# A change to a kernel

A Trainium2 kernel in raw Bass. Each change is traced through the code before it is run; then its result is given, and at the end why.

## The inputs

From the reference program:

~~~python
D_MODEL = 2048
BATCH = 1
SEQ = 512
DEPTH = 1
N_MIXERS = 4
N_SWA = (DEPTH + 3) // N_MIXERS
N_RWKV = (DEPTH + 2) // N_MIXERS
N_MLSTM = (DEPTH + 1) // N_MIXERS
N_FOX = DEPTH // N_MIXERS
SWA_HEAD_DIM = 64
SWA_HEADS = D_MODEL // SWA_HEAD_DIM
SWA_KV_HEADS = SWA_HEADS // 8
SWA_GROUP = SWA_HEADS // SWA_KV_HEADS
SWA_WIDTH = SWA_HEADS * SWA_HEAD_DIM
SWA_KV_WIDTH = SWA_KV_HEADS * SWA_HEAD_DIM
SWA_IN = 2 * SWA_WIDTH + 2 * SWA_KV_WIDTH
SWA_WINDOW = 128
SWA_BLOCK = 128
REL_BUCKETS = 32
REL_MAX_DIST = 128
RWKV_HEAD_DIM = 64
RWKV_HEADS = D_MODEL // RWKV_HEAD_DIM
RWKV_DECAY_LORA = 96
RWKV_AAA_LORA = 96
RWKV_N_MIX = 6
MLSTM_HEADS = 8
MLSTM_V_DIM = D_MODEL // MLSTM_HEADS
MLSTM_QK_DIM = MLSTM_V_DIM // 2
MLSTM_QK_WIDTH = MLSTM_HEADS * MLSTM_QK_DIM
MLSTM_V_WIDTH = MLSTM_HEADS * MLSTM_V_DIM
MLSTM_IN = 2 * MLSTM_QK_WIDTH + 3 * MLSTM_V_WIDTH + 2 * MLSTM_HEADS
MLSTM_CHUNK = 128
FOX_HEAD_DIM = 64
FOX_HEADS = D_MODEL // FOX_HEAD_DIM
FOX_BLOCK = 128
def setup_inputs(seed=0):
    out = dict(first_inputs(seed))
    for name, value in second_inputs(seed + 1).items():
        if name != "x":
            out[name + "_2"] = value
    return out
def setup_inputs(seed=0):
    import zlib
    import numpy as np
    out = dict(_drawn_inputs(seed))
    spreads = {}
    factors = {'swa_norm': 4.766,
     'swa_q_gain': 8.0,
     'swa_k_gain': 8.0,
     'swa_sinks': 8.0,
     'attn_norm_w_2': 4.489,
     'diff_subln_w_2': 7.967,
     'mla_q_norm_w_2': 8.0,
     'mla_kv_norm_w_2': 8.0,
     'final_norm_w_2': 2.865}
    for name, (base, spread) in spreads.items():
        noise = np.random.default_rng([zlib.crc32(name.encode()), seed]).standard_normal(out[name].shape)
        drawn = base * np.exp(spread * noise) if base else spread * noise
        out[name] = __import__('jax').numpy.asarray(drawn.astype(out[name].dtype))
    for name, factor in factors.items():
        out[name] = (out[name] * factor).astype(out[name].dtype)
    return out
~~~

## The kernel

This version passes the check below. Parts that the changes do not touch are left out, as marked.

~~~python
from contextlib import ExitStack
import math
import numpy as np
import concourse.bass as bass
from concourse import mybir
F32 = mybir.dt.float32
F32R = mybir.dt.float32r
ALU = mybir.AluOpType
ACT = mybir.ActivationFunctionType
AX = mybir.AxisListType
P = 128
D = 2048
S = 512
NT = S // P
KC = D // P
CW = 512
# ... lines 17 to 19 left out
HD = 64
KVH = 4
GROUP = 8
# ... lines 23 to 26 left out
X_AT = [0, 128, 256, 512, 1024, 1536, 2048]
# ... lines 28 to 30 left out
KEYS = S + META
HEADS = 8
QKD = 64
VD = 128
# ... lines 35 to 45 left out
H1 = [8, 9, 10, 11, 4, 5, 6, 7]
H2 = [12, 13, 14, 15, 0, 1, 2, 3]
HALF = S // 2
EARLY_WL = 8
# ... lines 50 to 82 left out
def build(nc, a, out):
    with ExitStack() as ctx:
# ... lines 85 to 97 left out
        def sem(name):
            return ctx.enter_context(nc.semaphore(name))
        setA_hi, SETA = place("setA_hi", [P, KC, S], F32R)
        setA_lo = sb("setA_lo", [P, KC, S], F32R)
        setB_hi, B_HI = place("setB_hi", [P, KC, S], F32R)
# ... lines 103 to 210 left out
        wl_hi = over("wl_hi", [P, 8, CW], SETA, F32R)
        wl_lo = over("wl_lo", [P, 8, CW], SETA + 16384, F32R)
        wl_raw = over("wl_raw", [P, 8, CW], SETA + 16384)
# ... lines 214 to 220 left out
        h2 = over("h2", [P, 3, NT, CW], MISC)
        acc = [ctx.enter_context(nc.psum_tensor(f"acc{t}", [P, CW], F32)) for t in range(NT)]
        sc2 = ctx.enter_context(nc.psum_tensor("sc2", [P, 2 * CW], F32))
        sc = [sc2[:, 0:CW], sc2[:, CW:2 * CW]]
        turn = [ctx.enter_context(nc.psum_tensor(f"turn{t}", [P, CW], F32)) for t in range(2)]
        o_ps = turn[1]
        x1_d = nc.dram_tensor("x1_d", (S, D), F32).ap()
        kv_d = nc.dram_tensor("kv_d", (KEYS, D), F32).ap()
        qa_d = nc.dram_tensor("qa_d", (S, HEADS * VD), F32).ap()
# ... lines 230 to 235 stand in the diff
        s_raw_2nd = [sem(f"s_raw_2nd{i}") for i in range(2)]
        s_hi, s_lo, s_used = sem("s_hi"), sem("s_lo"), sem("s_used")
        s_acc, s_evac = sem("s_acc"), sem("s_evac")
        s_turned, s_turn_hi, s_turn_lo = sem("s_turned"), sem("s_turn_hi"), sem("s_turn_lo")
        s_x = [sem(f"s_x_in{j}") for j in range(len(X_AT) - 1)]
        s_small, s_ident = sem("s_small"), sem("s_ident")
        s_half, s_rel = sem("s_half"), sem("s_rel")
        s_row_ps, s_row, s_row_d = sem("s_row_ps"), sem("s_row"), sem("s_row_d")
        s_bias = sem("s_bias")
        s_var, s_root = sem("s_var"), sem("s_root")
        ROOT_X, ROOT_K, ROOT_Q, ROOT_M, ROOT_2, ROOT_KV, ROOT_CQ, ROOT_O, ROOT_3 = 1, 2, 3, 11, 12, 13, 14, 15, 17
        s_d = sem("s_d")
        s_kn, s_qn, s_kdup = sem("s_kn"), sem("s_qn"), sem("s_kdup")
        s_qturn, s_qhi, s_qT = sem("s_qturn"), sem("s_qhi"), sem("s_qT")
        s_score, s_m, s_p = sem("s_score"), sem("s_m"), sem("s_p")
        s_tr, s_pT, s_pv, s_o = sem("s_tr"), sem("s_pT"), sem("s_pv"), sem("s_o")
        s_silu, s_og = sem("s_silu"), sem("s_og")
        s_xin, s_x1, s_x1d, s_gain_c = sem("s_xin"), sem("s_x1"), sem("s_x1d"), sem("s_gain_c")
        s_small2, s_out = sem("s_small2"), sem("s_out")
        s_meta_in, s_mturn, s_metaF, s_metaH, s_metaT = (sem("s_" + n) for n in ("meta_in", "mturn", "metaF", "metaH", "metaT"))
        s_meta, s_mtmp, s_mevac, s_mstage, s_mst = (sem("s_" + n) for n in ("meta", "mtmp", "mevac", "mstage", "mst"))
        s_kpe, s_kpe_ps, s_kpeT, s_ckvm = sem("s_kpe"), sem("s_kpe_ps"), sem("s_kpeT"), sem("s_ckvm")
        s_short = [sem(f"s_short{i}") for i in range(2)]
        s_st, s_gld, s_zero = sem("s_st"), sem("s_gld"), sem("s_zero")
        s_lam, s_alibi, s_fin_w, s_x1in, s_h2, s_fin = (sem("s_" + n) for n in ("lam", "alibi", "fin_w", "x1in", "h2", "fin"))
        s_qp_hi = sem("s_qp_hi")
        s_km_in, s_km_ps, s_km = sem("s_km_in"), sem("s_km_ps"), sem("s_km")
# ... lines 263 to 269 stand in the diff
            def __init__(self, kind):
                self.mla = kind == "mla"
                self.comps = 1 if self.mla else 2
                self.batches = 3 if self.mla else 2
                self.turn_after, self.values_after = (3, 5) if self.mla else (4, 6)
                self.ld_qk = [sem(f"s_{kind}_ld_qk{i}") for i in range(2)]
                self.ld_v = [sem(f"s_{kind}_ld_v{i}") for i in range(2)]
                (self.rope, self.full, self.free, self.score, self.m, self.p, self.w, self.pv, self.o, self.slope) = (
                    sem(f"s_{kind}_{n}") for n in ("rope", "full", "free", "score", "m", "p", "w", "pv", "o", "slope"))
# ... lines 279 to 287 left out
        Q_BASE, UQ, UKV = 324, 304, 316
        WB = Q_BASE + 7 * KC
        FIRST, SECOND = 32, 24
        F_LAST = WB + FIRST + SECOND
        def w_at(f):
            n = f - F_LAST
            if n < 0 or EARLY_WL <= n < EARLY_WL + 4:
                return w_hi[:, f % 4], w_lo[:, f % 4]
            if n < EARLY_WL:
                return wl_hi[:, n], wl_lo[:, n]
# ... lines 298 to 305 stand in the diff
            return wl_raw[:, n] if n < EARLY_WL else w_raw[:, 1 if n < 12 else 0, n % 4]
        last_bank = [acc[2], acc[3], turn[0], turn[1]]
        def unit_time(u):
            return 12 + 3 * u
        def turn_time(A, head, b):
            if head == 0:
# ... lines 312 to 320 left out
        def _(sp):
            w_in = a["swa_w_in"].rearrange("(q k p) c -> p q k c", p=P, k=4)
            w_out = a["swa_w_out"].rearrange("(q k p) c -> p q k c", p=P, k=4)
            def small(dst, src):
                sp.dma_start(dst, src).then_inc(s_small, 16)
            def load_chunk(w, col, q0, quads=(0, 1, 2, 3), odd=0):
                for q, rows in enumerate(quads):
                    sp.wait_ge(s_lo, 4 * (q0 + q) + 4)
                    sp.dma_start(w_raw[:, (q + odd) % 2], w[:, rows, :, col:col + CW]).then_inc(s_raw[(q + odd) % 2], 16)
            def load_x(j):
                cols = slice(X_AT[j], X_AT[j + 1])
                sp.dma_start(x_nat[:, :, cols], x2.rearrange("(t p) c -> p t c", p=P)[:, :, cols]).then_inc(s_x[j], 16)
            load_x(0)
            load_x(1)
            sp.dma_start(w_raw[:, 0, 1:4], w_in[:, 0, 1:4, 2048:2048 + CW]).then_inc(s_raw[0], 16)
# ... lines 336 to 351 left out
            for i in range(4):
                load_chunk(w_out, i * CW, i * 4 + 36)
            for dst, name in ((gain_cq, "mla_q_norm_w"), (gain_ckv, "mla_kv_norm_w"), (cos, "cos"), (sin, "sin"),
                              (cos_m, "cos_m"), (sin_m, "sin_m"), (slopes, "slopes")):
                sp.dma_start(dst[:] if name not in ("cos", "sin") else dst[:].rearrange("p t d -> p (t d)"),
                             a[name]).then_inc(s_small2, 16)
            sp.dma_start(subln[:], a["diff_subln_w"].partition_broadcast(P)).then_inc(s_small2, 16)
            sp.wait_ge(s_row_d, 16)
            sp.dma_start(mask[:], a["mask"]).then_inc(s_small2, 16)
            w_in2 = a["w_in"].rearrange("(q k p) c -> p q k c", p=P, k=4)
            w_out2 = a["w_out"].rearrange("(q k p) c -> p q k c", p=P, k=4)
# ... lines 363 to 368 left out
            for j in range(3):
                q = 76 + j
                sp.wait_ge(s_lo, 4 * q + 4)
                sp.dma_start(w_raw[:, q % 2], w_uq[:, :, j * CW:(j + 1) * CW]).then_inc(s_raw[q % 2], 16)
            for j in range(2):
                q = 79 + j
                sp.wait_ge(s_lo, 4 * q + 4)
                sp.dma_start(w_raw[:, q % 2, 0:2], w_ukv[:, :, 2 * j * CW:(2 * j + 1) * CW]).then_inc(s_raw[q % 2], 16)
                sp.dma_start(w_raw[:, q % 2, 2:4], w_ukv[:, :, (2 * j + 1) * CW:(2 * j + 2) * CW]).then_inc(s_raw_2nd[j], 16)
# ... lines 378 to 383 left out
            load_chunk(w_out2, 0, 105, quads=[k // 4 for k in ORDER[::4]], odd=1)
            w_rows = a["w_out"].rearrange("(k p) (c w) -> k p c w", p=P, w=CW)
            for w in range(16):
                if w < 2:
                    sp.wait_ge(s_lo, 4 * w + 440)
# ... lines 389 to 400 stand in the diff
                    sp.dma_start(wl_raw[:, n:n + 4], w_out2[:, ORDER[n] // 4, :, 3 * CW:D]).then_inc(s_wl, 16)
            for n in (8, 12):
                sp.wait_ge(s_wlo, FIRST + (21 if n == 8 else 24))
                sp.dma_start(w_raw[:, 1 if n == 8 else 0], w_out2[:, ORDER[n] // 4, :, 3 * CW:D]).then_inc(s_raw[1 if n == 8 else 0], 16)
            for t in range(NT):
                rows = out[t * P:(t + 1) * P, :].rearrange("p (c w) -> p c w", c=4)
                first = 0 if t < NT - 1 else 2
                sp.wait_ge(s_fin, 2 * t + 1)
                sp.dma_start(rows[:, first:3], h2[:, first:3, t]).then_inc(s_out, 16)
                sp.wait_ge(s_fin, 2 * t + 2)
                sp.dma_start(rows[:, 3], h2_last[:, t]).then_inc(s_out, 16)
            sp.wait_ge(s_out, 16 * (2 * NT + 1))
        @block.tensor
        def _(pe):
            mm = nc.tensor.matmul
            def project(n, c, k, t, hi, lo, cols=CW, K=KC, kc=None):
                if t == 0:
                    pe.wait_ge(s_lo, n + 8 + 1)
                if k == 0:
                    pe.wait_ge(s_evac, 4 * c + t + 1)
                rows = slice(t * P, (t + 1) * P)
                kc = k if kc is None else kc
                wh, wl = (w[:, 0:cols] for w in w_at(n))
                mm(acc[t][:, 0:cols], hi[:, kc, rows], wh, start=(k == 0), stop=False)
                mm(acc[t][:, 0:cols], hi[:, kc, rows], wl, start=False, stop=False)
                last = mm(acc[t][:, 0:cols], lo[:, kc, rows], wh, start=False, stop=(k == K - 1))
                if t == NT - 1:
                    last.then_inc(s_used, 1)
                elif k == K - 1:
                    last.then_inc(s_acc, 1)
            def project_meta(n, m, k, lhs, cols=CW, K=KC, slot=None):
# ... lines 432 to 434 left out
                mm(sc[0][0:FULL, 0:cols], lhs[:, k], w_hi[:, slot, 0:cols], start=(k == 0), stop=False)
                last = mm(sc[0][0:FULL, 0:cols], lhs[:, k], w_lo[:, slot, 0:cols], start=False, stop=(k == K - 1))
# ... lines 437 to 636 left out
            def scores2(A, i, u, comp):
# ... lines 638 to 643 left out
                q = slice(j * P, (j + 1) * P)
                rows = slice(0, P) if A.mla else slice(comp * QKD, (comp + 1) * QKD)
                start = score_at(A, u, comp)
                cuts = [0, width(j)] if j < NT - 1 else [0, BANK_CUT, width(j)]
                for first, end in zip(cuts, cuts[1:]):
                    keys = slice(first, end)
                    dst = sc2[:, start + keys.start:start + keys.stop]
                    last = mm(dst, qnT[rows, buf, q], knT[rows, buf, keys], start=True, stop=not A.mla)
# ... lines 652 to 655 left out
            def turn_p2(A, i, u):
# ... lines 657 to 660 left out
                src = p2[:, u % 2, 0, KEYS - width(j):]
                nc.tensor.transpose(turn[1][0:META, P:2 * P], src[:, 0:META], ident[:])
                for b in range(j + 1):
                    last = nc.tensor.transpose(turn[0][:, b * P:(b + 1) * P], src[:, META + b * P:META + (b + 1) * P], ident[:])
# ... lines 665 to 715 left out
            def gate_turn(b, f, og, src=stage):
                if f == 0:
                    pe.wait_ge(s_og, og)
                turn4(b + f, f % 2, [src[:, t, f * P:(f + 1) * P] for t in range(NT)])
            for k in range(KC):
                for t in range(NT):
                    project(Q_BASE + 4 * KC + k, 30, k, t, setA_hi, setA_lo)
                if 5 <= k < 9:
                    gate_turn(54, k - 5, 5)
                if 9 <= k < 13:
                    gate_turn(58, k - 9, 6, gate_0)
            for k in range(KC):
                for t in range(NT):
                    project(Q_BASE + 5 * KC + k, 31, k, t, setA_hi, setA_lo)
                if 9 <= k < 13:
# ... lines 731 to 738 stand in the diff
                    project(Q_BASE + 6 * KC + k, 32, k, t, setB_hi, setB_lo, kc=ORDER[k])
            def product(p, i, hi, lo, dst, start, stop):
                wh, wl = w_at(WB + p)
                mm(dst, hi, wh, start=start, stop=False)
                mm(dst, hi, wl, start=False, stop=False)
                last = mm(dst, lo, wh, start=False, stop=stop)
                if i == 1:
                    last.then_inc(s_used, 1)
                elif stop:
                    last.then_inc(s_prod, 1)
            pe.wait_ge(s_s, 4)
            for m in range(8):
                for j in range(4):
                    p = 4 * m + j
                    pe.wait_ge(s_wlo, p + 1)
                    for i in range(2):
                        top, low = slice(i * P, (i + 1) * P), slice(HALF + i * P, HALF + (i + 1) * P)
                        if j == 0:
                            product(p, i, setB_hi[:, H1[m], top], setB_lo[:, H1[m], top], turn[i][:], m == 0, m == 7)
                        elif j == 1:
                            product(p, i, sx_hi[:, 1, m, top], sx_lo[:, 1, m, top], sc[i], m == 0, m == 7)
                        elif j == 2:
                            if m == 0:
                                pe.wait_ge(s_evac, 4 * 33 + i + 1)
                            product(p, i, sx_hi[:, 0, m, top], sx_lo[:, 0, m, top], acc[i][:], m == 0, m == 7)
                        else:
                            if m == 0:
                                pe.wait_ge(s_evac, 4 * 33 + 2 + i + 1)
                            product(p, i, setB_hi[:, H2[m], low], setB_lo[:, H2[m], low], acc[2 + i][:], m == 0, m == 7)
            for m in range(8):
                for j in range(3):
                    p = FIRST + 3 * m + j
                    pe.wait_ge(s_wlo, p + 1)
                    for i in range(2):
                        top = slice(i * P, (i + 1) * P)
                        if j == 0:
                            if m == 0:
                                pe.wait_ge(s_v, i + 1)
                            product(p, i, setB_hi[:, H2[m], top], setB_lo[:, H2[m], top], turn[i][:], m == 0, m == 7)
                        elif j == 1:
                            product(p, i, sy_hi[:, 0, m, top], sy_lo[:, 0, m, top], sc[i], m == 0, m == 7)
                        else:
                            if m == 0:
                                pe.wait_ge(s_w, i + 1)
                            product(p, i, sy_hi[:, 1, m, top], sy_lo[:, 1, m, top], acc[i][:], m == 0, m == 7)
            def project_last(n, t):
                rows, bank = slice(t * P, (t + 1) * P), last_bank[t]
                if n == 0:
                    if t < 2:
# ... lines 788 to 795 stand in the diff
                last = mm(bank[:], setB_lo[:, ORDER[n], rows], wh, start=False, stop=(n == KC - 1))
                if n == KC - 1:
                    last.then_inc(s_lastacc, 1)
            for n in range(KC):
                for t in range(2):
                    project_last(n, t)
# ... lines 802 to 805 left out
        def _(act):
            def split_hi(n0, i, k):
                f = n0 + k + AHEAD
                if f + i * KC >= WB:
                    group_hi(f + i * KC - WB)
# ... lines 811 to 813 left out
                    act.wait_ge(s_raw[q % 2], i * 32 + 16 * (q // 2 + 1))
                    if f in (UKV, UKV + 4):
                        act.wait_ge(s_raw_2nd[(f - UKV) // 4], 16)
                act.wait_ge(s_used, i * KC + f + 1)
                nc.scalar.activation(w_hi[:, f % 4], w_raw[:, q % 2, f % 4], ACT.Copy).then_inc(s_hi, 1)
            def group_hi(p):
# ... lines 820 to 829 stand in the diff
                if n < EARLY_WL:
                    act.wait_ge(s_wl, 16 * (n // 4 + 1))
# ... lines 832 to 838 stand in the diff
                    if t < NT - 1:
                        act.wait_ge(s_acc, 3 * c + t + 1)
                    else:
                        act.wait_ge(s_used, end + 4)
                    nc.scalar.activation(dst[:, t, 0:cols], acc[t][:, 0:cols], ACT.Copy,
                                         scale=scale[:, t:t + 1] if scale is not None else 1.0).then_inc(s_evac, 1)
            def evacuate_meta(m, cols=CW):
                act.wait_ge(s_meta, m + 1)
                nc.scalar.activation(tmp_m[:, 0:cols], sc[0][32:32 + META, 0:cols], ACT.Copy).then_inc(s_mtmp, 1)
            def stored(chunk):
                act.wait_ge(s_short[chunk % 2], 16 * ((chunk - 18) // 2 + 1))
            def store(c, dst, col, m=None, src=stage, signal=s_st):
                cols = slice(col, col + CW)
                act.wait_ge(s_evac, 4 * c + 8)
                act.dma_start(dst[0:S, :].rearrange("(t p) c -> p t c", p=P)[:, :, cols], src[:]).then_inc(signal, 16)
                if m is not None:
                    cols = slice(col, col + CW)
                    act.wait_ge(s_mstage, m + 1)
                    act.dma_start(dst[S:KEYS, cols], stage_m[:]).then_inc(s_mst, 16)
            def turn_hi(b, bank, dst, gain):
                act.wait_ge(s_turned, b + 1)
                nc.scalar.activation(dst, turn[bank][:], ACT.Copy, scale=gain).then_inc(s_turn_hi, 1)
# ... lines 861 to 866 left out
            nc.scalar.activation(warmed[:], ident[:, 0:1], ACT.Copy)
            act.wait_ge(s_w0, 16)
            nc.scalar.activation(w_hi[:, 0], w_raw[:, 0, 0], ACT.Copy).then_inc(s_hi, 1)
            act.wait_ge(s_gain_in, 16)
            turn_hi(0, 0, setA_hi[:, 0], gain_in[:, 0:1])
            act.wait_ge(s_raw[0], 16)
            for f in range(1, AHEAD):
                nc.scalar.activation(w_hi[:, f], w_raw[:, 0, f], ACT.Copy).then_inc(s_hi, 1)
            for k in range(KC):
                if k + 1 < KC:
                    turn_hi(k + 1, (k + 1) % 2, setA_hi[:, k + 1], gain_in[:, k + 1:k + 2])
# ... lines 878 to 881 left out
            nc.scalar.activation(bias_row[:], sc[0][0:32, 0:BIAS_W], ACT.Copy).then_inc(s_row, 1)
# ... lines 883 to 896 left out
            def keep_pT(g, u):
                act.wait_ge(s_tr, g * UNITS + u + 1 + EARLY)
                act.wait_ge(s_pv, g * UNITS + u + 1)
                nc.scalar.activation(pT[:, u % 2].rearrange("p a q -> p (a q)"), turn[0][:], ACT.Copy).then_inc(s_pT, 1)
            def keep_qT(g, b):
                act.wait_ge(s_qturn, g * 5 + b + 1)
                if b == 0:
                    nc.scalar.activation(kT_hi[:], turn[1][:], ACT.Copy).then_inc(s_qhi, 1)
                    return
                for h in range(2):
                    rows = slice(h * HD, (h + 1) * HD)
                    last = nc.scalar.activation(head_T(b, h)[rows], turn[(b + 1) % 2][rows], ACT.Copy)
                last.then_inc(s_qhi, 1)
            for g in range(4):
                for H in range(32):
                    if H == 1:
                        act.wait_ge(s_row_d, 16)
                        act.wait_ge(s_o, g * UNITS + 1)
                        flat, heads = row_d.rearrange("h q m -> h (q m)"), slice(g * GROUP, (g + 1) * GROUP)
# ... lines 916 to 930 left out
            for i in range(3):
                for k in range(KC):
# ... lines 933 to 935 left out
                    if 5 <= k < 9:
                        turn_hi(i * 4 + (16 + k - 5), (k - 5) % 2, setB_hi[:, bass.ds(i * 4 + (k - 5), 1)].rearrange("p o s -> p (o s)"), 1.0)
                evacuate(i + 6, r_x)
            def load_residual(c):
# ... lines 940 to 943 left out
                cols = slice(c * CW, (c + 1) * CW)
                act.dma_start(x_in[:], a["x"].rearrange("(t p) c -> p t c", p=P)[:, :, cols]).then_inc(s_xin, 16)
            def store_x1(c):
                cols = slice(c * CW, (c + 1) * CW)
                act.wait_ge(s_x1, c + 1)
                act.dma_start(x1_d.rearrange("(t p) c -> p t c", p=P)[:, :, cols], stage[:]).then_inc(s_x1d, 16)
# ... lines 950 to 952 left out
            for k in range(KC):
# ... lines 954 to 963 left out
                if k == 14:
                    act.wait_ge(s_metaF, 1)
                    nc.scalar.activation(metaT[:, :, 0:META], meta_f[:], ACT.Copy).then_inc(s_metaH, 1)
# ... lines 967 to 1029 left out
            for c in range(3):
                for k in range(4):
                    split_hi(UQ + 4 * c, 0, k)
                    if k == 0:
                        if c == 0:
                            store(18, kv_d, 3 * CW, 4, signal=s_short[0])
                        else:
                            store(18 + c, qb_d, (c - 1) * CW, src=stages[(c - 1) % 2], signal=s_short[c % 2])
                stored(max(18, 17 + c))
                evacuate(19 + c, r_cq, end=UQ + 4 * c + 4, dst=stages[c % 2])
            for c in range(4):
                for k in range(2):
                    split_hi(UKV + 2 * c, 0, k)
                    if k == 0:
                        if c == 0:
                            store(21, qb_d, 2 * CW, src=stages[0], signal=s_short[1])
                        else:
                            store(21 + c, kvb_d, (c - 1) * CW, 4 + c, src=stages[c % 2], signal=s_short[(21 + c) % 2])
# ... lines 1048 to 1051 left out
            def keep_head(A, i, head, b):
# ... lines 1053 to 1056 left out
                if b == 0:
                    last = nc.scalar.activation(qnT[:, buf], turn[0][:], ACT.Copy, scale=scale)
                elif b < A.batches - 1:
                    nc.scalar.activation(qpT[ROPE:P, buf], turn[0][ROPE:P, :], ACT.Copy, scale=scale).then_inc(s_qp_hi, 1)
                    return
                else:
                    nc.scalar.activation(knT[:, buf, META:KEYS], turn[0][:], ACT.Copy)
                    meta = turn[1][:, 0:META] if A.mla else diff_kmT[:, (4 * i + head) * META:(4 * i + head + 1) * META]
                    last = nc.scalar.activation(knT[:, buf, 0:META], meta, ACT.Copy)
# ... lines 1066 to 1071 left out
            def keep_pT2(A, i, u):
# ... lines 1073 to 1076 left out
                nc.scalar.activation(pT2[:, u % 2, 0:n], turn[0][:, 0:n], ACT.Copy)
                nc.scalar.activation(pTm[0:META, u % 2], turn[1][0:META, P:2 * P], ACT.Copy).then_inc(A.free, 1)
# ... lines 1079 to 1105 left out
            nc.scalar.activation(diff_kmT[:], turn[1][:, 0:HEADS * META], ACT.Copy).then_inc(s_km, 1)
# ... lines 1107 to 1109 left out
            def gate_sigmoid2(src=stage):
                nc.scalar.activation(work[:], src[:], ACT.Sigmoid).then_inc(s_silu, 1)
            act.wait_ge(DIFF.pv, 2 * NU + EARLY)
            act.dma_start(gate_0[:], gate_d.rearrange("(t p) c -> p t c", p=P)).then_inc(s_gld, 16)
            for k in range(KC):
# ... lines 1115 to 1122 left out
                if 5 <= k < 9:
                    turn_hi(54 + k - 5, (k - 5) % 2, setB_hi[:, 12 + k - 5], 1.0)
                if 9 <= k < 13:
                    turn_hi(58 + k - 9, (k - 9) % 2, setB_hi[:, 8 + k - 9], 1.0)
            evacuate(30, r_2, end=Q_BASE + 5 * KC)
            for k in range(KC):
                split_hi(Q_BASE + 5 * KC, 0, k)
                if k == 0:
                    act.wait_ge(s_evac, 4 * 30 + 8)
                    act.wait_ge(s_sf, 1)
                    gate_sigmoid2()
                if 9 <= k < 13:
                    turn_hi(62 + k - 9, (k - 9) % 2, setB_hi[:, k - 9], 1.0)
            evacuate(31, r_2, end=Q_BASE + 6 * KC)
            def load_x1(c):
                cols = slice(c * CW, (c + 1) * CW)
                act.dma_start(h2[:, c], x1_d.rearrange("(t p) c -> p t c", p=P)[:, :, cols]).then_inc(s_x1in, 16)
            def split_s(b):
                act.wait_ge(s_sf, b + 1)
                pairs = slice(4 * b, 4 * b + 4)
                nc.scalar.activation(sx_hi[:, :, pairs], sf[:, 0:2], ACT.Copy).then_inc(s_shi, 1)
                nc.scalar.activation(sy_hi[:, :, pairs], sf[:, 2:4], ACT.Copy).then_inc(s_shi, 1)
            def square(n, src, total):
                if n >= NT:
                    act.wait_ge(s_sq, n - NT + 1)
                nc.scalar.activation(x_in[:, n % NT], src, ACT.Square, accum_out=total).then_inc(s_sq, 1)
            for k in range(KC):
                split_hi(Q_BASE + 6 * KC, 0, k)
                if k == 0:
                    act.wait_ge(s_evac, 4 * 31 + 8)
                    gate_sigmoid2()
# ... lines 1154 to 1166 stand in the diff
            group_hi(AHEAD)
            act.wait_ge(s_used, WB + 4)
# ... lines 1169 to 1174 stand in the diff
                        square(t, h2[:, 0, t], ss_h[:, t, 0:1])
            for p in range(FIRST, FIRST + SECOND):
                group_hi(p)
                if p == FIRST:
                    for i in range(2):
                        if i == 0:
                            act.wait_ge(s_prod, 1)
                        else:
                            act.wait_ge(s_used, WB + FIRST - 4 + 5)
                        nc.scalar.activation(c_p[:, i], turn[i][:], ACT.Copy).then_inc(s_p1, 1)
                if (p - FIRST) % 3 == 2 and 3 <= (p - FIRST) // 3 < 7:
                    n = 2 * ((p - FIRST) // 3 - 3)
                    last_hi(n)
                    last_hi(n + 1)
            for n in range(EARLY_WL, KC):
                last_hi(n)
                if n == EARLY_WL:
                    act.wait_ge(s_used, F_LAST + 4)
                    act.dma_start(w_final[:], a["final_norm_w"].partition_broadcast(P)).then_inc(s_fin_w, 16)
                    act.dma_start(h2_last[:], x1_d.rearrange("(t p) c -> p t c", p=P)[:, :, 3 * CW:D]).then_inc(s_x1last, 16)
            for n, (c, t) in enumerate(((1, 0), (1, 1), (2, 2), (2, 3), (1, 2), (1, 3), (2, 0), (2, 1))):
                act.wait_ge(s_h2, n + 2)
                square(4 + n, h2[:, c, t], ss_h[:, t, c:c + 1])
# ... lines 1198 to 1202 left out
            nc.scalar.activation(h2[:, 0:2, last], h2[:, 0:2, last], ACT.Copy, scale=r_3[:, last:NT]).then_inc(s_fin_last, 1)
            act.wait_ge(s_fin_last, 1)
            act.dma_start(out[last * P:S, :].rearrange("p (c w) -> p c w", c=4)[:, 0:2], h2[:, 0:2, last]).then_inc(s_out, 16)
        @block.gpsimd
        def _(pool):
            def split_lo(n0, i, k):
                f = n0 + k + AHEAD
                if f + i * KC >= WB:
                    return
                pool.wait_ge(s_hi, i * KC + f + 1)
                hi, lo = w_at(f + i * KC)
                nc.gpsimd.tensor_tensor(lo, w_raw[:, (f // 4) % 2, f % 4], hi.bitcast(F32), ALU.subtract).then_inc(s_lo, 1)
            def root(dst, src, n, count, rows=P):
                pool.wait_ge(s_var, count)
                nc.gpsimd.tensor_tensor(dst, src, half[0:rows, 0:n], ALU.pow).then_inc(s_root, 1)
            pool.sem_inc(s_lo, 8)
# ... lines 1219 to 1223 left out
            for f in range(AHEAD):
                pool.wait_ge(s_hi, f + 1)
                nc.gpsimd.tensor_tensor(w_lo[:, f], w_raw[:, 0, f], w_hi[:, f].bitcast(F32), ALU.subtract).then_inc(s_lo, 1)
# ... lines 1227 to 1234 left out
            for g in range(4):
                for H in range(32):
                    if H % 2 == 0:
                        split_lo(2 * KC, g, H // 2)
                    if H in (1, 2):
                        cols = slice(16 * (H - 1), 16 * H)
                        root(r_q[:, cols], ss_q[:, cols], 16, g * 2 + (ROOT_Q + H - 1))
            for i in range(3):
                for k in range(KC):
                    split_lo(6 * KC, i, k)
            for k in range(KC):
                split_lo(9 * KC, 0, k)
                if k == 8:
                    root(r_m[:], ss_m[:], 1, ROOT_M, META)
# ... lines 1249 to 1254 stand in the diff
                    if c == 13 and k == 9:
                        root(r_2[:], ss_1[:], NT, ROOT_2)
                    if c == 14 and k == 3:
# ... lines 1258 to 1266 stand in the diff
                buf = head % 2
                if not (A.mla and i == 0 and head < 2):
                    B, n, last = before(A, i, head)
                    pool.wait_ge(B.free, n * (4 * B.batches + NU) + (turned_by[B][last] + 1))
                q, k = (QB, 2 * VD) if A.mla else (VD, VD)
                qd, kd = (qb_d, kvb_d) if A.mla else (qa_d, kv_d)
                head += 4 * i
                pool.dma_start(nat_q[:, buf, :, 0:q], by_rows(qd, slice(head * q, (head + 1) * q))).then_inc(A.ld_qk[buf], 16)
                keys = slice(head * k, head * k + VD)
# ... lines 1276 to 1278 left out
            def load_v(A, i, head):
# ... lines 1280 to 1284 left out
                cols = slice(at_, at_ + VD)
                pool.dma_start(nat_v[:, buf], by_rows(kd, cols)).then_inc(A.ld_v[buf], 16)
                pool.dma_start(natm_v[0:META, buf], kd[S:KEYS, cols]).then_inc(A.ld_v[buf], 16)
# ... lines 1288 to 1342 left out
            attend_loads(DIFF, 1, Q_BASE + 2 * KC, None)
            for c in range(3):
                for k in range(KC):
                    split_lo(Q_BASE + 4 * KC, c, k)
                    if (c, k) == (0, 15):
# ... lines 1348 to 1355 stand in the diff
                root(r_3[:, t:t + 1], ss_2[:, t:t + 1], 1, ROOT_3 + t)
        @block.vector
        def _(dve):
            V = nc.vector
            def turn_lo(b, bank, dst, hi, gain):
                dve.wait_ge(s_turn_hi, b + 1)
                V.scalar_tensor_tensor(dst, turn[bank][:], gain, hi.bitcast(F32), ALU.mult, ALU.subtract).then_inc(s_turn_lo, 1)
# ... lines 1363 to 1403 left out
            def low_qT(g, b):
                dve.wait_ge(s_qhi, g * 5 + b + 1)
                if b == 0:
                    V.tensor_tensor(kT_lo[:], turn[1][:], kT_hi[:].bitcast(F32), ALU.subtract).then_inc(s_qT, 1)
                    return
                for h in range(2):
                    rows, rest = slice(h * HD, (h + 1) * HD), slice((1 - h) * HD, (2 - h) * HD)
                    last = V.tensor_tensor(head_T(b, h)[rest], turn[(b + 1) % 2][rows], head_T(b, h)[rows].bitcast(F32), ALU.subtract)
                last.then_inc(s_qT, 1)
            def soften(g, u):
# ... lines 1414 to 1424 left out
                V.tensor_tensor(sink_d[:, u % 2], negm[:, u % 2], sink_p[:, u % 2], ALU.subtract).then_inc(s_m, 1)
# ... lines 1426 to 1437 left out
            for g in range(4):
                link.base, link.n = g * BODY + start, 0
                for H in range(32):
                    if H == 0:
# ... lines 1442 to 1446 left out
                        for pair in ((0, 1), (2, 3)):
                            cols = slice(GROUP * pair[0], GROUP * (pair[1] + 1))
# ... lines 1449 to 1454 left out
                            V.tensor_scalar(ss_q[:, cols], ss_q[:, cols], 1.0 / HD, EPS, ALU.mult, ALU.add).then_inc(s_var, 1)
# ... lines 1456 to 1499 left out
            V.tensor_tensor(metaT[:, :, 32:32 + META], meta_f[:], metaT[:, :, 0:META].bitcast(F32),
                            ALU.subtract).then_inc(s_metaT, 1)
# ... lines 1502 to 1526 left out
            def keep_meta(m, r, cols=CW, stores=0):
                dve.wait_ge(s_mtmp, m + 1)
                V.tensor_tensor(sum_m[:, 0:cols], sc[0][0:META, 0:cols], tmp_m[:, 0:cols], ALU.add).then_inc(s_mevac, 1)
                dve.wait_ge(s_mevac, m + 2)
                dve.wait_ge(s_mst, stores * 16)
                V.tensor_scalar(stage_m[:, 0:cols], sum_m[:, 0:cols], r, None, ALU.mult).then_inc(s_mstage, 1)
# ... lines 1533 to 1615 left out
            def attend_body(A, i):
                for Q in range(4 * KC):
# ... lines 1618 to 1623 left out
                    for head in range(4):
# ... lines 1625 to 1630 left out
                        if A.mla and Q == turn_time(A, head, 1):
                            dve.wait_ge(s_qp_hi, i * 4 + (head + 1))
                            V.scalar_tensor_tensor(qpT[0:ROPE, head % 2], turn[0][ROPE:P, :], B_SCALE,
                                                   qpT[ROPE:P, head % 2].bitcast(F32), ALU.mult, ALU.subtract).then_inc(MLA.free, 1)
# ... lines 1635 to 1659 left out
            def gated_lo(b, kc):
                for f in range(4):
                    turn_lo(b + f, f % 2, setB_lo[:, kc + f], setB_hi[:, kc + f], 1.0)
            def gated_lo_sums(b, kc, other):
                dve.wait_ge(s_turn_lo, other + EARLY)
                first = 12 if kc == 8 else 0
                after(dve, V.tensor_tensor(turned_b[:], setB_hi[:, first:first + 4].bitcast(F32),
                                           setB_lo[:, first:first + 4].bitcast(F32), ALU.add))
                for f in range(4):
# ... lines 1669 to 1672 left out
                    after(dve, V.tensor_tensor(sf[:, 0, f], a2, b2, ALU.subtract))
                    after(dve, V.tensor_tensor(sf[:, 1, f], a1, sf[:, 0, f], ALU.subtract))
                    V.tensor_tensor(sf[:, 2, f], a2, sf[:, 2, f], ALU.subtract)
                    after(dve, V.tensor_tensor(sf[:, 3, f], b1, sf[:, 1, f], ALU.subtract))
                    turn_lo(b + f, f % 2, setB_lo[:, kc + f], setB_hi[:, kc + f], 1.0)
                V.memset(tick[:, 0:1], 0.0).then_inc(s_sf, 1)
            def split_s_lo(b):
                pairs = slice(4 * b, 4 * b + 4)
                dve.wait_ge(s_shi, 2 * b + 1)
                V.tensor_tensor(sx_lo[:, :, pairs], sf[:, 0:2], sx_hi[:, :, pairs].bitcast(F32), ALU.subtract).then_inc(s_s, 1)
                dve.wait_ge(s_shi, 2 * b + 2)
                V.tensor_tensor(sy_lo[:, :, pairs], sf[:, 2:4], sy_hi[:, :, pairs].bitcast(F32), ALU.subtract).then_inc(s_s, 1)
                dve.wait_ge(s_s, 2 * b + 2)
# ... lines 1686 to 1690 left out
            sub_scale(0, ROOT_O)
            sub_square(1)
            gate(6, o_nat[:, 0])
            gated_lo(62, 0)
            sub_scale(1, ROOT_O + 1)
            gate(7, o_nat[:, 1])
# ... lines 1697 to 1735 stand in the diff
                dve.wait_ge(s_p1, i + 1)
                V.tensor_tensor(c_d[:, i], sc[i], c_p[:, i], ALU.subtract).then_inc(s_v, 1)
            group_lo(FIRST + 1)
            group_lo(FIRST + 2)
            for i in range(2):
# ... lines 1741 to 1747 stand in the diff
                product_done(4, i, FIRST - 1)
                V.tensor_tensor(c_d[:, i], acc[2 + i][:], c_d[:, i], ALU.subtract).then_inc(s_dif, 1)
# ... lines 1750 to 1761 stand in the diff
                if m == 4:
                    dve.wait_ge(s_dif, 2)
                    after(dve, V.tensor_tensor(h2[:, 1, 2:4], h2[:, 1, 2:4], c_d, ALU.add))
            for i in range(2):
                product_done(5, i, FIRST + 21)
                V.tensor_tensor(h2[:, 1, i], turn[i][:], h2[:, 1, i], ALU.add).then_inc(s_h2, 1)
            for i in range(2):
                product_done(6, i, FIRST + 22)
                V.tensor_tensor(h2[:, 2, 2 + i], sc[i], h2[:, 2, 2 + i], ALU.add).then_inc(s_h2, 1)
            for i in range(2):
                V.scalar_tensor_tensor(h2[:, 1, 2 + i], sc[i], -1.0, h2[:, 1, 2 + i], ALU.mult, ALU.add).then_inc(s_h2, 1)
            for i in range(2):
                product_done(7, i, FIRST + 23)
                V.tensor_tensor(h2[:, 2, i], acc[i][:], h2[:, 2, i], ALU.add).then_inc(s_h2, 1)
# ... lines 1776 to 1778 left out
            for c in range(3):
                last = V.tensor_tensor(h2[:, c], h2[:, c], w_final[:, c * CW:(c + 1) * CW].unsqueeze(1).to_broadcast([P, NT, CW]), ALU.mult)
# ... lines 1781 to 1784 left out
            for t in range(NT):
                dve.wait_ge(s_lastacc, t + 1)
# ... lines 1787 to 1791 left out
                V.tensor_scalar(h2[:, first:3, t], h2[:, first:3, t], r_3[:, t:t + 1], None, ALU.mult).then_inc(s_fin, 1)
# ... lines 1793 to 1798 left out
def kernel(**inputs):
# ... lines 1800 to 1805 left out
    def give(name, v):
        arrays[f"in_{name}"] = v
        args[name] = nc.dram_tensor(f"in_{name}", v.shape, _mybir.dt.float32, kind="ExternalInput").ap()
# ... lines 1809 to 1819 left out
    out = nc.dram_tensor("out0", (S, D), _mybir.dt.float32, kind="ExternalOutput").ap()
# ... lines 1821 to 1823 left out
~~~

## The check

Each version is built for the chip and then run in the instruction-level simulator with its race detector on. The run must end, and the outputs must be finite and agree with the reference within bounds. A version can fail by a data race, a semaphore race, a deadlock, NaN or inf, wrong values, a read of memory that it has not written, or a refusal by the build. The simulator fills memory that was never written with NaN and refuses most reads of bytes that still belong to an earlier tile. The race detector takes semaphore waits and drains, with what follows from them, as order. Queue order serves between TensorE's matmuls and transposes, except in the row-tile case below; on another engine it does not order a compute instruction's write after an earlier compute instruction's read, whatever the distance. It also counts as data races, when nothing orders them, two engines on one PSUM bank and 32-partition quadrant, reads included; two matmuls from different row tiles of one tiling mode into one bank and quadrant; and two Pool instructions in which different Q7 cores both read or both write the same 16 partitions, the cores being counted from each operand's start partition. A wait on an engine's compute instruction covers its earlier compute instructions. Most reads of SBUF or PSUM bytes last written under another tensor's name are refused, padding included.

## Change 1, to the kernel above

~~~diff
--- before.py
+++ after.py
@@ -230,6 +230,7 @@
         qb_d = nc.dram_tensor("qb_d", (S, HEADS * QB), F32).ap()
         kvb_d = nc.dram_tensor("kvb_d", (KEYS, D), F32).ap()
         gate_d = nc.dram_tensor("gate_d", (S, CW), F32).ap()
+        sum_d = nc.dram_tensor("sum_d", (8, P, 4, CW), F32).ap()
         row_d = nc.dram_tensor("row_d", (KVH * GROUP, SKEW + 1, BIAS_W), F32).ap()
         s_w0, s_gain_in = sem("s_w0"), sem("s_gain_in")
         s_raw = [sem(f"s_raw{i}") for i in range(2)]
@@ -263,7 +264,9 @@
         s_sum, s_sq, s_fin_last, s_x1last = sem("s_sum"), sem("s_sq"), sem("s_fin_last"), sem("s_x1last")
         s_sf, s_shi, s_s = sem("s_sf"), sem("s_shi"), sem("s_s")
         s_wraw = [sem(f"s_wraw{i}") for i in range(2)]
-        s_sums, s_whi, s_wlo, s_wl = sem("s_sums"), sem("s_whi"), sem("s_wlo"), sem("s_wl")
+        s_whi, s_wlo, s_wl = sem("s_whi"), sem("s_wlo"), sem("s_wl")
+        s_block, s_sum2, s_sum3, s_sum4 = sem("s_block"), sem("s_sum2"), sem("s_sum3"), sem("s_sum4")
+        s_lasthi, s_lastlo = sem("s_lasthi"), sem("s_lastlo")
         s_prod, s_v, s_w, s_dif = sem("s_prod"), sem("s_v"), sem("s_w"), sem("s_dif")
         s_lastacc, s_p1 = sem("s_lastacc"), sem("s_p1")
         class Attend:
@@ -298,8 +301,8 @@
             return we_hi[:, n - 12], we_lo[:, n - 12]
         def group_of(p):
             if p < FIRST:
-                return p // 4, (0, 3, 1, 2)[p % 4]
-            return 8 + (p - FIRST) // 3, (0, 2, 1)[(p - FIRST) % 3]
+                return p // 4, p % 4
+            return 8 + (p - FIRST) // 3, (p - FIRST) % 3
         def group_raw(w):
             return w_raw[:, (w + 1) % 2]
         def last_raw(n):
@@ -389,12 +392,15 @@
                 else:
                     sp.wait_ge(s_wlo, 4 * (w - 1) if w < 10 else FIRST + 3 * (w - 9))
                 raw, m = group_raw(w), w % 8
+                if w == 0:
+                    sp.wait_ge(s_sum2, 4 * 32)
+                    sp.wait_ge(s_sum4, 4 * 16)
                 if w < 8:
-                    sp.dma_start(raw[:, 0:2], w_rows[H1[m], :, 1:3]).then_inc(s_wraw[w % 2], 16)
-                    sp.dma_start(raw[:, 2:4], w_rows[H2[m], :, 1:3]).then_inc(s_wraw[w % 2], 16)
+                    sp.dma_start(raw[:, 0], w_rows[H1[m], :, 1]).then_inc(s_wraw[w % 2], 16)
+                    sp.dma_start(raw[:, 1:4], sum_d[m, :, 0:3]).then_inc(s_wraw[w % 2], 16)
                 else:
-                    sp.dma_start(raw[:, 0:2], w_rows[H2[m], :, 1:3]).then_inc(s_wraw[w % 2], 16)
-                    sp.dma_start(raw[:, 2], w_rows[H1[m], :, 2]).then_inc(s_wraw[w % 2], 16)
+                    sp.dma_start(raw[:, 0:3:2], w_rows[H2[m], :, 1:3]).then_inc(s_wraw[w % 2], 16)
+                    sp.dma_start(raw[:, 1], sum_d[m, :, 3]).then_inc(s_wraw[w % 2], 16)
                 if w in (10, 12):
                     n = 2 * (w - 10)
                     sp.wait_ge(s_used, WB + FIRST + 4)
@@ -731,8 +737,8 @@
                     gate_turn(62, k - 9, 7)
             pe.wait_ge(s_turn_lo, 66 + EARLY)
             for k in range(KC):
-                if 5 <= k < 9:
-                    gate_turn(66, k - 5, 8)
+                if 7 <= k < 11:
+                    gate_turn(66, k - 7, 8)
                 if k >= 12:
                     pe.wait_ge(s_turn_lo, 66 + (k - 12) + 1 + EARLY)
                 for t in range(NT):
@@ -788,8 +794,10 @@
                         pe.wait_ge(s_dif, t + 1)
                     else:
                         pe.wait_ge(s_h2, t)
-                if t == 0:
-                    pe.wait_ge(s_lo, 8 + WB + n + 1)
+                if t == 0 and n < EARLY_WL:
+                    pe.wait_ge(s_lastlo, n + 1)
+                elif t == 0:
+                    pe.wait_ge(s_lo, 8 + WB + n - EARLY_WL + 1)
                 wh, wl = w_at(F_LAST + n)
                 mm(bank[:], setB_hi[:, ORDER[n], rows], wh, start=(n == 0), stop=False)
                 mm(bank[:], setB_hi[:, ORDER[n], rows], wl, start=False, stop=False)
@@ -820,10 +828,6 @@
                 w, r = group_of(p)
                 if r == 0:
                     act.wait_ge(s_wraw[w % 2], 32 * (w // 2 + 1))
-                elif p < FIRST:
-                    act.wait_ge(s_sums, 3 * w + {1: 1, 3: 2, 2: 3}[r])
-                elif r == 2:
-                    act.wait_ge(s_sums, 24 + w - 8 + 1)
                 act.wait_ge(s_used, WB + p + 1)
                 nc.scalar.activation(w_at(WB + p)[0], group_raw(w)[:, r], ACT.Copy).then_inc(s_whi, 1)
             def last_hi(n):
@@ -832,7 +836,7 @@
                 else:
                     act.wait_ge(s_raw[1 if n < 12 else 0], 880 if n < 12 else 896)
                     act.wait_ge(s_used, F_LAST - 4 + n - 8 + 5 if n < 12 else F_LAST + 4)
-                nc.scalar.activation(w_at(F_LAST + n)[0], last_raw(n), ACT.Copy).then_inc(s_hi, 1)
+                nc.scalar.activation(w_at(F_LAST + n)[0], last_raw(n), ACT.Copy).then_inc(s_lasthi if n < EARLY_WL else s_hi, 1)
             def evacuate(c, scale, end=None, cols=CW, dst=stage):
                 end = (c + 1) * KC if end is None else end
                 for t in range(NT):
@@ -1154,13 +1158,12 @@
                 if k == 1:
                     act.wait_ge(s_used, Q_BASE + 6 * KC + 4)
                     split_s(0)
-                if 5 <= k < 9:
-                    turn_hi(66 + k - 5, (k - 5) % 2, setB_hi[:, 4 + k - 5], 1.0)
-                if k == 10:
+                if 7 <= k < 11:
+                    turn_hi(66 + k - 7, (k - 7) % 2, setB_hi[:, 4 + k - 7], 1.0)
+                if k == 8:
+                    load_x1(0)
+                if k == 11:
                     split_s(1)
-                    act.wait_ge(s_s, 4)
-                    for c in range(3):
-                        load_x1(c)
             for t in range(NT - 1):
                 act.wait_ge(s_acc, 3 * 32 + t + 1)
                 nc.scalar.activation(stage[:, t], acc[t][:], ACT.Copy).then_inc(s_evac, 1)
@@ -1169,6 +1172,9 @@
             nc.scalar.activation(stage[:, 3], acc[3][:], ACT.Copy).then_inc(s_evac, 1)
             for p in range(AHEAD + 1, FIRST):
                 group_hi(p)
+                if p in (8, 16):
+                    act.wait_ge(s_s, 4)
+                    load_x1(p // 8)
                 if p == 23:
                     act.wait_ge(s_h2, 1)
                     for t in range(NT):
@@ -1249,6 +1255,23 @@
             for i in range(3):
                 for k in range(KC):
                     split_lo(10 * KC, i, k)
+            def block_sums(i, k):
+                rows = slice(2 * i, 2 * i + 2)
+                top, low = (a["w_out"][h[2 * i] * P:(h[2 * i] + 2) * P].rearrange("(m p) (c w) -> m p c w", p=P, w=CW) for h in (H1, H2))
+                if k in (0, 1, 2, 3):
+                    src = (low[:, :, 2], top[:, :, 1], low[:, :, 1], top[:, :, 2])[k]
+                    pool.dma_start(sum_d[rows, :, k], src).then_inc(s_block, 16)
+                elif k == 7:
+                    pool.wait_ge(s_block, 64 * (i + 1))
+                    pool.dma_start(sum_d[rows, :, 1], top[:, :, 2], accum_op=ALU.add).then_inc(s_sum2, 16)
+                elif k == 8:
+                    pool.dma_start(sum_d[rows, :, 3], low[:, :, 2], accum_op=ALU.add).then_inc(s_sum2, 16)
+                elif k == 11:
+                    pool.wait_ge(s_sum2, 32 * (i + 1))
+                    pool.dma_start(sum_d[rows, :, 0], sum_d[rows, :, 1], accum_op=ALU.add).then_inc(s_sum3, 16)
+                elif k == 14:
+                    pool.wait_ge(s_sum3, 16 * (i + 1))
+                    pool.dma_start(sum_d[rows, :, 2], sum_d[rows, :, 0], accum_op=ALU.add).then_inc(s_sum4, 16)
             for c in (13, 14, 15):
                 for k in range(KC):
                     split_lo(c * KC, 0, k)
@@ -1258,9 +1281,12 @@
                         root(r_kv[:], ss_kv[:], NT + 1, ROOT_KV)
                     if c == 15 and k == 3:
                         root(r_cq[:], ss_cq[:], NT, ROOT_CQ)
+                    if c == 15:
+                        block_sums(0, k)
             for i in range(3):
                 for k in range(KC):
                     split_lo(16 * KC, i, k)
+                    block_sums(i + 1, k)
             def by_rows(d, cols):
                 return d[0:S, cols].rearrange("(t p) c -> p t c", p=P)
             def load_qk(A, i, head):
@@ -1348,8 +1374,8 @@
                         root(r_o, ss_o, NT * 4, ROOT_O)
                     if (c, k) == (1, 5):
                         root(r_o, ss_o, NT * 4, ROOT_O + 1)
-            for n in range(KC):
-                pool.wait_ge(s_hi, WB + n + 1)
+            for n in range(EARLY_WL, KC):
+                pool.wait_ge(s_hi, WB + n - EARLY_WL + 1)
                 hi, lo = w_at(F_LAST + n)
                 nc.gpsimd.tensor_tensor(lo, last_raw(n), hi.bitcast(F32), ALU.subtract).then_inc(s_lo, 1)
             for t in range(NT):
@@ -1697,39 +1723,27 @@
             split_s_lo(0)
             gated_lo_sums(66, 4, 66)
             split_s_lo(1)
-            def add(raw, dst, src):
-                return V.tensor_tensor(raw[:, dst], raw[:, src], raw[:, dst], ALU.add).then_inc(s_sums, 1)
-            def group_sums(w):
-                dve.wait_ge(s_wraw[w % 2], 32 * (w // 2 + 1))
-                raw = group_raw(w)
-                if w < 8:
-                    add(raw, 1, 0)
-                    dve.wait_ge(s_sums, 3 * w + 1)
-                    add(raw, 3, 1)
-                    dve.wait_ge(s_sums, 3 * w + 2)
-                    add(raw, 2, 3)
-                else:
-                    add(raw, 2, 1)
             def group_lo(p):
                 w, r = group_of(p)
                 dve.wait_ge(s_whi, p + 1)
                 hi, lo = w_at(WB + p)
                 V.tensor_tensor(lo, group_raw(w)[:, r], hi.bitcast(F32), ALU.subtract).then_inc(s_wlo, 1)
+            def last_lo(n):
+                dve.wait_ge(s_lasthi, n + 1)
+                V.tensor_tensor(wl_lo[:, n], wl_raw[:, n], wl_hi[:, n].bitcast(F32), ALU.subtract).then_inc(s_lastlo, 1)
             def product_done(n, i, p):
                 if i == 0:
                     dve.wait_ge(s_prod, n)
                 else:
                     dve.wait_ge(s_used, WB + p + 5)
             for m in range(8):
-                group_sums(m)
                 for j in range(4):
                     group_lo(4 * m + j)
                 if m == 3:
                     dve.wait_ge(s_evac, 4 * 33 + 4)
-                    dve.wait_ge(s_x1in, 48)
+                    dve.wait_ge(s_x1in, 16)
                     V.tensor_tensor(h2[:, 0], h2[:, 0], stage[:], ALU.add).then_inc(s_h2, 1)
                     dve.wait_ge(s_h2, 1)
-            group_sums(8)
             group_lo(FIRST)
             for i in range(2):
                 product_done(2, i, FIRST - 3)
@@ -1741,7 +1755,6 @@
                 dve.wait_ge(s_v, i + 1)
                 product_done(3, i, FIRST - 2)
                 V.tensor_tensor(c_w[:, i], acc[i][:], c_d[:, i], ALU.add).then_inc(s_w, 1)
-            group_sums(9)
             group_lo(FIRST + 3)
             dve.wait_ge(s_w, 2)
             for i in range(2):
@@ -1750,12 +1763,15 @@
             group_lo(FIRST + 4)
             group_lo(FIRST + 5)
             for m in range(2, 8):
-                group_sums(8 + m)
                 for j in range(3):
                     group_lo(FIRST + 3 * m + j)
+                if 3 <= m < 7:
+                    last_lo(2 * m - 6)
+                    last_lo(2 * m - 5)
                 if m == 5:
                     after(dve, V.tensor_tensor(h2[:, 1, 0:2], h2[:, 1, 0:2], c_p, ALU.add))
                 if m == 2:
+                    dve.wait_ge(s_x1in, 48)
                     after(dve, V.tensor_tensor(h2[:, 2, 0:2], h2[:, 2, 0:2], c_w, ALU.add))
                 if m == 3:
                     after(dve, V.tensor_tensor(h2[:, 2, 2:4], h2[:, 2, 2:4], c_w, ALU.add))
~~~

### Trace

1. Hunks in order.
- DRAM tensor `sum_d` (8, P, 4, CW) is added.
- `s_sums` goes. `s_block`, `s_sum2..4`, `s_lasthi` and `s_lastlo` come.
- `group_of` uses natural chunk order.
- SP waits for the sums at w = 0 and loads `sum_d` into `raw`.
- PE moves `gate_turn(66..)` to k = 7..10; `project_last` waits `s_lastlo` for n < 8.
- ACT drops the `s_sums` waits, signals `s_lasthi`, and moves its turns. It splits `load_x1` into three places: k == 8, p == 8, p == 16.
- Pool gains `block_sums`; its last loop starts at 8.
- DVE loses `group_sums`, gains `last_lo`, and waits `s_x1in` at 16 and later 48.

2. Algebra of the sums. Call the H1 columns t1, t2 and the H2 columns l1, l2. Before, raw1 = t1+t2, raw3 = that + l2, raw2 = that + l1, consumed in order 0, 3, 1, 2: t1, t1+t2+l2, t1+t2, all four. Now k = 0..3 stores l2, t1, l1, t2. k = 7 makes column 1 = t1+t2, k = 8 makes column 3 = t2+l2, k = 11 makes column 0 = l2+t1+t2, and k = 14 makes column 2 = all four. `raw[:, 1:4]` takes columns 0..2, giving the same order. For w >= 8, `raw[:, 0:3:2]` holds l1 and l2 and raw1 is t2+l2; old order 0, 2, 1 was l1, t2+l2, l2. The values agree.

3. Rows. `h[2*i] * P:(h[2*i] + 2) * P` needs consecutive pairs: H1 8,9 / 10,11 / 4,5 / 6,7 and H2 12,13 / 14,15 / 0,1 / 2,3. All hold. Source and destination are both [2, 128, 512].

4. Are the accumulates ordered? Group i puts four increments on `s_block`. The wait is 64(i+1), and group i+1 issues only after it on the same sequencer. Columns 1 and 3 wait there; column 0 waits `s_sum2` 32(i+1), column 2 waits `s_sum3` 16(i+1). The Trainium skill's DMA page says accumulating DMAs belong on GpSimd and need the earlier DMA's semaphore; both are met. Groups i = 0..3 run once each (c == 15, then three loops). SP waits 128 and 64, exactly the totals; the last of each column is covered.

5. `raw` reuse. SP at w = 2 waits `s_wlo` 4, at w = 10 FIRST+3, which is the end of w-2. DVE `group_lo` comes after `s_whi`, and ACT waited `s_wraw` at r == 0, so removing the DVE wait leaves the read covered. Each w still has two DMAs, 32.

6. Last-column counters. `s_hi` and `s_lo` no longer count n < 8, so n = 8 gives `s_hi` WB+1 and `s_lo` 8+WB+1: both match. SP's 440 and 444 lie within 436+8. `last_lo` writes `wl_lo` on the bytes of `wl_raw[:, n]`, read by the same instruction, after `s_lasthi`. m = 3..6 gives n = 0..7 on both engines.

7. Deadlock? `last_lo(0)` needs `last_hi(0)` after p = FIRST+11, which needs the load issued at w = 10, which needs only FIRST+3 and FIRST used products. `last_lo(4)` after m = 5 needs the load at w = 12, needing FIRST+9. Neither closes a cycle.

8. Moved turns. PE and ACT both use k = 7..10. At k = 11 ACT first splits f = 435, then `split_s(1)` waits for `s_sf` 2, whose turns ended at ACT k = 10. PE at k = 12 waits for the first `turn_lo`, already possible. No cycle.

9. `load_x1(0)` at k == 8 writes `h2[:, 0]` without the earlier `s_s` 4 wait. `turn_hi(67)` has passed there, so PE saw `s_og` 8. Which tensors hold the first 8 KiB at MISC stands in left-out lines; nothing is concluded.

10. `s_x1in`: can different increments meet the wait at 16? All three loads signal it: `dma_start(h2[:, c], ...).then_inc(s_x1in, 16)`. DVE at m == 3 has done `group_lo(12..15)`; `group_lo(15)` waited `s_whi` 16, so ACT had run `group_hi(15)`. ACT issued `load_x1(1)` after `group_hi(8)`. So at `dve.wait_ge(s_x1in, 16)` loads 0 and 1 have both certainly been issued, 32 increments in all.

11. Is load 0 known complete before load 1 is issued? Between k == 8 and p == 8, ACT waits on `s_sf`, `s_acc`, `s_used`, `s_wraw` and `s_s` in the printed lines. None follows from load 0's completion; no printed line but the DVE ones waits on `s_x1in`. Both loads are on ACT's queue, but the skill's DMA page says completion is not FIFO per issuing engine and that two in-flight DMAs sharing a semaphore let "≥ 16" pass before the first has landed. The old wait of 48 took all three loads; the new one does not.

12. Is the gap closed otherwise? The guarded read is `V.tensor_tensor(h2[:, 0], h2[:, 0], stage[:], ALU.add)`, which needs load 0 itself. `s_evac` orders only `stage`. Nothing closes it. A counter-sign is `s_wl`: loads at w = 10 and 12 share it, and `last_hi(0)` waits 16 though the second may be issued by then; that code passes. There the second load is merely unordered with the wait; here the extra load is always issued before it. Elsewhere (`s_raw`, `s_wraw`, `s_short`, `s_x`) loads in flight together have separate semaphores.

13. The later wait at 48 precedes the first DVE use of `h2[:, 2]` at m == 2 and of `h2[:, 1]` at m == 4: total, unambiguous.

14. Weighing. Sums, orders and counters check out. The standing fault is the wait of 16 on `s_x1in`, which increments of load 1 can meet on every schedule's ordering; the forecast is a semaphore race, reported there before any value differs. The doubt is how strictly loads on one queue are treated, and the unseen tenants at MISC.

Verdict before the run: it fails with a semaphore race (chance of passing: 38 in 100).

### Result

The version failed with a semaphore race.

~~~text
SemaphoreRace: DVE (I-16386) waits for semaphore $174 s_x1in >= 16, which can be met by Activation (I-12663) (incremented it to 16) and also by Activation (I-12710) (incremented it to 32): on hardware the wait may pass after either.
~~~

## Trying a fix

Steps 10 to 12 found it: DVE's `s_x1in` >= 16 is met by I-12663 (load 0, to 16) or I-12710 (load 1, to 32). Load 1 must be issued after load 0 completes. Step 12's `s_wl` pair also shares one semaphore and gets the same order.

~~~diff
--- before.py
+++ after.py
@@ -404,4 +404,5 @@
                 if w in (10, 12):
                     n = 2 * (w - 10)
+                    sp.wait_ge(s_wl, 4 * n)
                     sp.wait_ge(s_used, WB + FIRST + 4)
                     sp.dma_start(wl_raw[:, n:n + 4], w_out2[:, ORDER[n] // 4, :, 3 * CW:D]).then_inc(s_wl, 16)
@@ -1175,4 +1176,5 @@
                 if p in (8, 16):
                     act.wait_ge(s_s, 4)
+                    act.wait_ge(s_x1in, 16 * (p // 8))
                     load_x1(p // 8)
                 if p == 23:
~~~

ACT now waits for 16 before load 1 and 32 before load 2, so every uncounted increment follows the counted ones. SP's waits of 0 and 16 do likewise for `s_wl`. Each wait needs only loads already issued by the same engine, so no cycle arises. What remains is anything the stop hid: the early writes into `h2` with unseen tenants, and `last_lo`, whose counters agree on paper. Chance of passing: 81 in 100.

The patched version passed the check.

The pass bears out the cause and the early writes into `h2`; it was not run on a chip. The patch cures the fault, giving up the overlap of the three loads and holding ACT until loads 0 and 1 have landed. "Load 1 must be issued after load 0 completes" was too strict: issuing it only after the DVE wait of 16, or giving load 0 its own semaphore, would also remove the race. The wait of 32 before load 2 adds more order than the DVE wait of 16 needs. The added `s_wl` wait is not proven: no run tested it alone, and the kernel before the change passed without it.

## Why change 1 failed

The rule, from the Trainium skill's DMA page: DMAs on one issuing engine need not complete in FIFO order, and two in flight on one semaphore can let a partial wait pass early. Before the change the wait was for the total of all three loads, so no mixture could meet it. On a chip, `V.tensor_tensor(h2[:, 0], h2[:, 0], stage[:], ALU.add)` could read bytes not yet landed (not run).

The trace in hindsight. Steps 10 to 12 decided it.

The `f = 435` of step 8 takes `AHEAD` as 4, and its value stands in a left-out line. The list of ACT waits in step 11 is incomplete: `turn_hi` also waits for `s_turned` at k = 9 and 10, and `split_hi` for `s_raw[0]` at k = 9. No printed line makes those depend on load 0, so the conclusion holds.

Step 12 is too broad on `s_wraw`: the two DMAs of one `w` share one semaphore, and that is unambiguous because the wait is for their total of 32. Its "merely unordered with the wait" does not by itself make `s_wl` safe: an uncounted increment is safe when ordered after the wait or after the counted increments.

Step 9 rested on left-out lines about what shares MISC; the patched version keeps that early load and passes, which settles it for the checker. The doubt about loads on one queue is settled for `s_x1in`: the checker did not take their queue order.

To carry over. When a wait counts only some of the DMAs on a shared semaphore, as after a wait is lowered from the total to a part, check that each DMA it does not count is ordered after the wait or after the completion of those it counts. If one is ordered after neither, the wait may be ambiguous; cures are to wait for the total, to give the counted DMAs their own semaphore, or to issue the other one only after that wait or after a wait for the counted ones.
